# A change to a kernel

A Trainium2 kernel in raw Bass. Each change is traced through the code before it is run; then its result is given, and at the end why.

## The inputs

From the reference program:

~~~python
D_MODEL = 1024
BATCH = 1
SEQ = 1024
DEPTH = 1
HEAD_DIM = 64
A_HEADS = 8
A_KV = 2
A_REP = A_HEADS // A_KV
A_WINDOW = 128
A_BLOCK = 128
B_HEADS = 8
B_KV = 2
B_REP = B_HEADS // B_KV
CMP_LEN = 32
CMP_STRIDE = 16
CMP_HIDDEN = 256
SEL_BLOCK = 64
SEL_TOPN = 16
SEL_Q_CHUNK = 64
B_WINDOW = 512
B_WIN_BLOCK = 128
N_BUCKETS = 32
MAX_EXACT = 16
MAX_DIST = 128
TOTAL_HEADS = A_HEADS + B_HEADS
N_GROUPS = 4
EXPERTS_PER_GROUP = 8
N_EXPERTS = N_GROUPS * EXPERTS_PER_GROUP
TOP_K_IN_GROUP = 2
EXPERT_FF = 512
MOE_BLOCK = 128
RMS_EPS = 1e-5
NEG = -1e30
FORCE = 1e9
A_QW = A_HEADS * HEAD_DIM
A_KVW = A_KV * HEAD_DIM
B_QW = B_HEADS * HEAD_DIM
B_KVW = B_KV * HEAD_DIM
IN_SIZES = (A_QW, A_KVW, A_KVW, B_QW, B_KVW, B_KVW, B_KVW, B_KVW, B_KVW, B_KVW, 3 * B_HEADS, 2 * D_MODEL)
IN_COLS = sum(IN_SIZES)
kernel_name = "hybrid_swa_sink_nsa_hier_moe"
_drawn_inputs = setup_inputs
def setup_inputs(seed: int = 0) -> dict:
    key = jax.random.key(seed)
    keys = iter(jax.random.split(key, 24))
    nrm = lambda shape, scale: jax.random.normal(next(keys), shape, jnp.float32) * scale
    L = DEPTH
    return {
        "x": nrm((BATCH, SEQ, D_MODEL), 1.0),
        "rel_bias": nrm((N_BUCKETS, TOTAL_HEADS), 0.5),
        "norm_mix": 1.0 + nrm((L, D_MODEL), 0.1),
        "w_in": nrm((L, D_MODEL, IN_COLS), D_MODEL ** -0.5),
        "a_sinks": nrm((L, A_HEADS), 0.5),
        "cmp_pos_k": nrm((L, CMP_LEN, HEAD_DIM), 0.5),
        "cmp_w1_k": nrm((L, CMP_LEN * HEAD_DIM, CMP_HIDDEN), (CMP_LEN * HEAD_DIM) ** -0.5),
        "cmp_w2_k": nrm((L, CMP_HIDDEN, HEAD_DIM), CMP_HIDDEN ** -0.5),
        "cmp_pos_v": nrm((L, CMP_LEN, HEAD_DIM), 0.5),
        "cmp_w1_v": nrm((L, CMP_LEN * HEAD_DIM, CMP_HIDDEN), (CMP_LEN * HEAD_DIM) ** -0.5),
        "cmp_w2_v": nrm((L, CMP_HIDDEN, HEAD_DIM), CMP_HIDDEN ** -0.5),
        "w_br_a": nrm((L, A_QW, D_MODEL), A_QW ** -0.5),
        "w_br_b": nrm((L, B_QW, D_MODEL), B_QW ** -0.5),
        "w_out": nrm((L, D_MODEL, D_MODEL), D_MODEL ** -0.5),
        "norm_ffn": 1.0 + nrm((L, D_MODEL), 0.1),
        "w_group": nrm((L, D_MODEL, N_GROUPS), D_MODEL ** -0.5),
        "b_group": nrm((L, N_GROUPS), 0.01),
        "w_expert": nrm((L, D_MODEL, N_EXPERTS), D_MODEL ** -0.5),
        "b_expert": nrm((L, N_EXPERTS), 0.01),
        "w1": nrm((L, N_EXPERTS, D_MODEL, EXPERT_FF), D_MODEL ** -0.5),
        "w3": nrm((L, N_EXPERTS, D_MODEL, EXPERT_FF), D_MODEL ** -0.5),
        "w2": nrm((L, N_EXPERTS, EXPERT_FF, D_MODEL), EXPERT_FF ** -0.5),
        "norm_final": 1.0 + nrm((D_MODEL,), 0.1),
    }
def setup_inputs(seed=0):
    import zlib
    import numpy as np
    out = dict(_drawn_inputs(seed))
    spreads = {}
    factors = {'a_sinks': 6.97, 'b_group': 3.968, 'b_expert': 4.384}
    for name, (base, spread) in spreads.items():
        noise = np.random.default_rng([zlib.crc32(name.encode()), seed]).standard_normal(out[name].shape)
        drawn = base * np.exp(spread * noise) if base else spread * noise
        out[name] = __import__('jax').numpy.asarray(drawn.astype(out[name].dtype))
    for name, factor in factors.items():
        out[name] = (out[name] * factor).astype(out[name].dtype)
    return out
~~~

## The kernel

This version passes the check below. Parts that the changes do not touch are left out, as marked.

~~~python
from contextlib import ExitStack
import numpy as np
import concourse.bass as bass
from concourse import mybir
F32 = mybir.dt.float32
BF16 = mybir.dt.bfloat16
I32 = mybir.dt.int32
ALU = mybir.AluOpType
ACT = mybir.ActivationFunctionType
X = mybir.AxisListType.X
P = 128
SEQ = 1024
D = 1024
DH = 64
# ... lines 15 to 17 left out
NE = 32
NG = 4
EPG = NE // NG
# ... lines 21 to 28 stand in the diff
SC = DH ** -0.5
GELU_C = 0.7978845608028654
# ... lines 31 to 56 left out
def build(nc, t, out):
    ctx = ExitStack()
    def sb(name, shape, dt=F32):
        return ctx.enter_context(nc.sbuf_tensor(name, shape, dt))
    def sem(name):
        return ctx.enter_context(nc.semaphore(name))
    def scratch(name, shape, dt=F32):
        return nc.dram_tensor(name, shape, dt, kind="Internal").ap()
# ... lines 65 to 71 stand in the diff
    BA = sb("BA", [P, 25600])
    def wa(a, b, pat=None, /, **kw):
        v = WA[:, a:b]
        return v.rearrange(pat, **kw) if pat else v
    def ba(a, b, pat=None, /, **kw):
        v = BA[:, a:b]
        return v.rearrange(pat, **kw) if pat else v
    hnT = wa(0, 8192, "p (k t) -> p k t", k=KT)
# ... lines 80 to 83 left out
    no_row = wa(20480, 20992).bitcast(I32)
# ... lines 85 to 88 left out
    xt = [wa(10496 + 1024 * i, 11520 + 1024 * i) for i in range(5)] + [wa(22528, 23552), wa(23552, 24576), ba(13312, 14336)]
# ... lines 90 to 97 left out
    xs = ba(17408, 19456, "p (b n) -> p b n", b=2)
    ws = ba(19456, 25600, "p (s k n) -> p s k n", s=6, k=KT)
    pT = ba(7168, 22528, "p (s g r t) -> p s g r t", s=15, g=2, r=REP)
    PB = ba(22528, 25600, "p (b n) -> p b n", b=3)
    SLOT0 = {"S": 0, "W": 8, "A": 13}
    wout = ba(0, 8192, "p (k n) -> p k n", k=KT)
    mT = ba(8192, 16384, "p (t k n) -> p t k n", t=TT, k=KT)
# ... lines 105 to 109 left out
    ident = sb("ident", [P, P])
    tri = sb("tri", [P, P], BF16)
    ones = sb("ones", [P, P], BF16)
    winmask = sb("winmask", [P, P], BF16)
    cmpmask = sb("cmpmask", [P, TT, 64], BF16)
    gT = sb("gT", [P, KT])
# ... lines 116 to 125 left out
    eps_t = sb("eps_t", [P, 1])
    stat = sb("stat", [P, 3, TT])
    rowok = sb("rowok", [P, 1])
    mx = sb("mx", [P, 4, 8])
    ngm = sb("ngm", [P, 4, 2])
    den = sb("den", [P, 4, 8])
    esk = sb("esk", [P, 4, 2])
    rin = sb("rin", [P, 4, 8])
# ... lines 134 to 140 stand in the diff
        kz_zero bias_ps bias_vec bias_out bias_in dve_step pool_step xblk_done hid_ps gelu_act gelu_dve cmp_ps cmp_done
# ... lines 142 to 149 stand in the diff
    w_in_k = w_in.rearrange("(k p) n -> p k n", p=P)
    blocks = [("kc", BKC, BKC + 64), ("vc", BVC, BVC + 64)]
# ... lines 152 to 185 left out
    NS = len(slots)
    def slot(s):
# ... lines 188 to 193 stand in the diff
    for n, u in enumerate(units):
        spent += unit_cost(u)
# ... lines 196 to 201 left out
                tile_done_at.setdefault(n, []).append(step_no // KT - 1)
        steps_at.append(here)
# ... lines 204 to 218 stand in the diff
    fjunk = wa(16384, 17408)
    slot_at = [(wa, 0), (wa, 12288), (ba, 12288)]
    W1 = [at(o, o + 4096, "p (k n) -> p k n", k=KT) for at, o in slot_at]
    W3 = [at(o + 4096, o + 8192, "p (k n) -> p k n", k=KT) for at, o in slot_at]
    W2 = [at(o + 8192, o + 12288, "p (k n) -> p k n", k=4) for at, o in slot_at]
    NW = len(slot_at)
# ... lines 225 to 241 left out
    entry = small[:, 368:496].bitcast(I32).rearrange("p (t n) -> p t n", t=TT)
    slotx_i = small[:, 496:512].bitcast(I32).rearrange("p (t c) -> p t c", c=2)
    cnt_i = ba(5312, 5344).bitcast(I32)
    nblk_i = ba(5344, 5376).bitcast(I32)
    starts_f = ba(5376, 5376 + NE + 1)
    base32 = ba(5440, 5472)
    moved = ba(5472, 5488)
    reach, far, block_row, number = ba(5504, 5536), ba(5536, 5537), ba(5537, 5538), ba(5538, 5539)
    block_row_i = BA[0:1, 5540:5540 + P].bitcast(I32)
# ... lines 251 to 261 stand in the diff
    rbias = ba(24320, 24356)
    junk2 = ba(24576, 25600)
    wdiag = ba(24576, 25600, "p (j c n) -> p j c n", j=TT // 2, c=2)
# ... lines 265 to 271 stand in the diff
            src = t[name].rearrange(order, p=P)[bass.ds(e, 1)].rearrange("e p k n -> (e p) k n")
            sp.dma_start(dst[par][:, :, :], src).then_inc(S[f"we{3 * par + j}"], 16)
    def summed(i):
        return fin_h[:, i, :] if i % 2 else PS[:, i:i + 2, :].rearrange("p a n -> p (a n)")
    def store_out(sp, i):
        sp.wait_ge(S["comb_done"], i + 1)
# ... lines 278 to 287 left out
    def evacuate(eng, name, c, h, bank, copy):
        ps = PS[:, bank, :]
        tk = 512 * h
        if name in ("kc", "vc"):
            w = "kv".index(name[0])
            cut = 1 if h == 0 else 0
            for g in range(2):
                src = ps[DH * g:DH * g + DH, :]
# ... lines 296 to 322 left out
    def _(sp):
# ... lines 324 to 361 left out
        sp.wait_ge(S["xs_ready"], TT)
        for wi in range(2):
            gate_weights(wi)
        sp.wait_ge(S["kz_zero"], 1)
# ... lines 366 to 369 left out
        for n in range(NGT):
            dt, j, hf = n // 4, n // 2 % 2, n % 2
            sp.wait_ge(S["gate_act"], n + 1)
            sp.dma_start(gates_d[dt, :, j, 512 * hf:512 * hf + 512], gst[:, n % 2, :]).then_inc(S[f"gst{n % 2}"], 16)
# ... lines 374 to 380 stand in the diff
        for b in range(2):
            sp.wait_ge(S[f"gst{b}"], 16 * NGT // 2)
        for dt in range(KT):
# ... lines 384 to 387 left out
            for j in range(2):
                for g in range(2):
                    sp.dma_start(wbr[DH * g:DH * g + DH, b, 4 * j:4 * j + 4, :],
                                 wbr_d[j][g, :, :, P * dt:P * dt + P]).then_inc(S[f"m_in{b}"], 16)
            sp.dma_start(gin[:, b, :, :], gates_d[dt]).then_inc(S[f"m_in{b}"], 16)
            if dt == 2:
                sp.wait_ge(S["t_done"], len(groups))
# ... lines 395 to 404 stand in the diff
            if i >= 2:
                sp.wait_ge(S["h2_done"], i - 1)
# ... lines 407 to 411 left out
            if i >= 1:
                sp.wait_ge(S["h2_done"], i)
                sp.dma_start(h2_d[P * (i - 1):P * i, :], h2[:, (i - 1) % 2, :]).then_inc(S[f"h2_st{(i - 1) % 2}"], 16)
                store_normed(i - 1)
        sp.wait_ge(S["h2_done"], TT)
        sp.dma_start(h2_d[SEQ - P:SEQ, :], h2[:, (TT - 1) % 2, :]).then_inc(S[f"h2_st{(TT - 1) % 2}"], 16)
# ... lines 418 to 422 left out
        load_expert(sp, 2, 2, rows_first=True)
        sp.wait_ge(S["routed"], 1)
        def reload(e, par):
            used = sp.value_load(starts_i[0:1, bass.ds(e - NW + 1, 1)], min_val=1, max_val=MAXB)
# ... lines 427 to 441 left out
    def _(pe):
# ... lines 443 to 445 left out
        pe.wait_ge(S["const_ready"], 1)
        def turn_tokens(i):
            pe.wait_ge(S["xs_ready"], i + 1)
            if i >= 2:
                pe.wait_ge(S["hnT_done"], i - 1)
            for k in range(KT):
# ... lines 452 to 457 stand in the diff
            pe.wait_ge(S["xblk_done"], w + 1)
# ... lines 459 to 464 left out
        for j, (name, c, h) in enumerate(jobs):
            evacuated(j)
            if j in (0, 2):
                pe.wait_ge(S["hnT_done"], 4 if j == 0 else TT)
# ... lines 469 to 506 left out
        def scores(u):
# ... lines 508 to 523 left out
            if br == "A":
                for g in range(2):
                    rows = slice(DH * g, DH * g + DH)
# ... lines 527 to 532 left out
            else:
                w = 1 if br == "S" else 2
                for a in range(0, n, 512):
                    e = min(n, a + 512)
                    for g in range(2):
                        rows, bank = slice(DH * g, DH * g + DH), 2 * ((u + g) % 2) + a // 512
# ... lines 539 to 542 left out
        def turn(u):
            i, br, h, kbs = units[u]
            pe.wait_ge(S["scaled"], u + 1)
            for n in range(first_group[u], first_group[u + 1]):
                if n >= 2:
                    pe.wait_ge(S["evac_act" if n % 2 == 0 else "evac_dve"], n // 2)
                for m, (g, kb) in enumerate(groups[n][1]):
                    if br == "A":
                        src = PB[:, u % 3, P * (len(kbs) * g + kb):P * (len(kbs) * g + kb) + P]
                    elif br == "C":
                        src = pc[:, 2 * kb:2 * kb + 2, :]
                    else:
                        src = PB[:, u % 3, P * kb:P * kb + P]
                    mm = pe.transpose(PS[:, 4 + n % 2, P * m:P * m + P], src, ident[:, :])
                mm.then_inc(S["t_done"], 1)
        def values(i, br):
# ... lines 559 to 569 left out
            else:
                bank, w = 7, "ASW".index(br)
# ... lines 572 to 653 left out
        for i in range(TT):
            if i >= 2:
                pe.wait_ge(S["h2_done"], i - 1)
# ... lines 657 to 663 left out
                router(i - 1)
# ... lines 665 to 685 stand in the diff
        pe.wait_ge(S["x_blk"], 16)
        turn_rows()
# ... lines 688 to 727 stand in the diff
            i = 2 * j
            pe.wait_ge(S[f"fin_in{i}"], 16)
            for n in range(2):
                cols = slice(512 * n, 512 * n + 512)
                pe.matmul(PS[:, 2 * j + n, :], ident[:, :], fin_h[:, i, cols], start=True, stop=False)
# ... lines 733 to 737 left out
            mm.then_inc(S["fin_ps"], 1)
    @block.scalar
# ... lines 740 to 746 stand in the diff
            act.wait_ge(S["act_step"], i + 1)
            nc.scalar.activation(stat[:, 1, i:i + 1], stat[:, 0, i:i + 1], ACT.Sqrt, bias=eps_t[:, :],
                                 scale=1.0 / D).then_inc(S["std_done"], 1)
        for j, (name, c, h) in enumerate(jobs):
# ... lines 751 to 755 left out
            if j in (15, 23):
                w = 0 if j == 15 else 1
                act.wait_ge(S["gelu_arg"], w + 1)
# ... lines 759 to 769 left out
        def exponential(n):
# ... lines 771 to 784 left out
            else:
                src = PS[:, s0:s0 + 2, :].rearrange("p a n -> p (a n)")[:, 0:nk]
# ... lines 787 to 819 left out
        for i in range(TT + 1):
# ... lines 821 to 827 left out
            if i < TT:
                act.wait_ge(S["h2_done"], i + 1)
                nc.scalar.activation(junk2[:, :], h2[:, i % 2, :], ACT.Square,
                                     accum_out=stat[:, 0, i:i + 1]).then_inc(S["act_step"], 1)
                act.wait_ge(S["act_step"], TT + i + 1)
# ... lines 833 to 864 stand in the diff
                act.wait_ge(S["comb_sum"], i // 2 + 1)
            else:
                act.wait_ge(S["fin_ps"], i // 2 + 1)
            nc.scalar.activation(fjunk[:, :], summed(i), ACT.Square,
                                 accum_out=stat[:, 0, i:i + 1]).then_inc(S["act_step"], 1)
            act.wait_ge(S["act_step"], 2 * TT + i + 1)
            nc.scalar.activation(stat[:, 1, i:i + 1], stat[:, 0, i:i + 1], ACT.Sqrt, bias=eps_t[:, :],
                                 scale=1.0 / D).then_inc(S["comb_std"], 1)
    @block.vector
    def _(dve):
        steps = [0]
        def step(ins):
            steps[0] += 1
# ... lines 878 to 897 stand in the diff
            dve.tensor_tensor(xblk[:, :, :, :], src, pos[:, w, :].unsqueeze(2).unsqueeze(3).to_broadcast([P, 16, 2, NB]),
                              ALU.add).then_inc(S["xblk_done"], 1)
# ... lines 900 to 910 left out
                dve.tensor_scalar(nsink[:, :, :], sinks[:, :, :], -1.0, None, ALU.mult).then_inc(S["nsink_done"], 1)
# ... lines 912 to 925 left out
                dve.tensor_tensor(gel[:, 0, :], gel[:, 0, :], gel[:, 2, :], ALU.mult).then_inc(S["gelu_arg"], 1)
# ... lines 927 to 1032 left out
        def choose(m):
# ... lines 1034 to 1042 left out
            dve.tensor_tensor(assign[:, NE * m:NE * m + NE], onehot[:, m, 0, :], onehot[:, m, 1, :], ALU.add) \
                .then_inc(S["assigned"], 1)
            step(dve.tensor_tensor(hit[:, m:m + 1], onehot[:, m, 0, 0:1], onehot[:, m, 1, 0:1], ALU.add))
        def place(m):
            dve.wait_ge(S["route_ps"], m + 1)
            step(dve.tensor_tensor(row32, next_row, PS[:, 7, 0:NE], ALU.add))
            dve.tensor_scalar(sel[:, m, :], sel_no, row32[:, 0:1], hit[:, m:m + 1], ALU.is_equal, ALU.mult) \
                .then_inc(S["sel_done"], 1)
            step(dve.tensor_tensor(next_row, next_row, PS[:, 7, NE:2 * NE], ALU.add))
# ... lines 1052 to 1058 stand in the diff
        dve.wait_ge(S["wr_ready"], 1)
        dve.wait_ge(S["tables"], 1)
        for i in range(TT + 1):
# ... lines 1062 to 1066 left out
            if i < TT:
# ... lines 1068 to 1073 left out
                src = PS[:, 2 * (i % 2):2 * (i % 2) + 2, :].rearrange("p a n -> p (a n)")
                dve.scalar_tensor_tensor(h2[:, i % 2, :], src, 0.5, xr[:, i % 2, :], ALU.mult, ALU.add) \
                    .then_inc(S["h2_done"], 1)
                dve.wait_ge(S["h2_std"], i + 1)
                dve.wait_ge(S["h2_done"], i + 1)
                step(dve.reciprocal(stat[:, 2, i:i + 1], stat[:, 1, i:i + 1]))
                dve.scalar_tensor_tensor(mT[:, i, :, :], h2[:, i % 2, :].rearrange("p (n k) -> p k n", k=KT),
                                         stat[:, 2, i:i + 1], gff.rearrange("p (n k) -> p k n", k=KT),
                                         ALU.mult, ALU.mult).then_inc(S["hn2_done"], 1)
# ... lines 1083 to 1090 stand in the diff
            dst = starts_f[:, 1:NE + 1] if k == 4 else sums[1 - k % 2][:, 16:48]
            step(dve.tensor_tensor(dst, src[:, 16:48], src[:, 16 - far_by:48 - far_by], ALU.add))
        step(dve.tensor_copy(starts_i[:, :], starts_f[:, :]))
        dve.sem_inc(S["routed"], 1)
        step(dve.tensor_tensor(G4[3][:, :, :], lgs[:, :, 0:NG], top[:, 0, :].unsqueeze(2).to_broadcast([P, TT, NG]), ALU.subtract))
        dve.tensor_tensor(G8[4], top[:, 2, :], top[:, 1, :], ALU.subtract).then_inc(S["route_arg"], 1)
# ... lines 1097 to 1099 left out
        dve.scalar_tensor_tensor(block_row, number, float(SLOTS), far, ALU.mult, ALU.add).then_inc(S["row_col"], 1)
        dve.wait_ge(S["row_ps"], 1)
        dve.tensor_copy(block_row_i, PS[0:1, 6, 0:P]).then_inc(S["row_tab"], 1)
# ... lines 1103 to 1106 left out
        dve.tensor_tensor(slots_i[:, :, :].rearrange("p c t -> p t c"), moved.rearrange("p (t c) -> p t c", c=2), slot_f,
                          ALU.add).then_inc(S["slots_done"], 1)
        dve.wait_ge(S["route_exp"], 1)
        step(dve.tensor_reduce(G8[6], G4[4][:, :, :], X, ALU.add))
        step(dve.scalar_tensor_tensor(G8[7], G8[5], 1.0, G8[6], ALU.add, ALU.mult))
        step(dve.reciprocal(tokw[:, 0, :], G8[7]))
        step(dve.tensor_tensor(tokw[:, 1, :], tokw[:, 0, :], G8[5], ALU.mult))
        for j in range(TT // 2):
# ... lines 1115 to 1134 stand in the diff
                return
            dve.wait_ge(S[f"fin_in{i}"], 16)
# ... lines 1137 to 1139 left out
            dve.scalar_tensor_tensor(fin_h[:, i, :], fin_y[:, i, 1, :], tokw[:, 1, i:i + 1], fin_h[:, i, :],
                                     ALU.mult, ALU.add).then_inc(S["comb_sum"], 1)
        for n in range(TT + 1):
# ... lines 1143 to 1147 left out
            dve.wait_ge(S["comb_std"], i + 1)
            step(dve.reciprocal(stat[:, 2, i:i + 1], stat[:, 1, i:i + 1]))
            dve.scalar_tensor_tensor(fin_h[:, i, :], summed(i), stat[:, 2, i:i + 1], gfin[:, :],
                                     ALU.mult, ALU.mult).then_inc(S["comb_done"], 1)
    @block.gpsimd
    def _(pool):
        steps = [0]
        def step(ins):
            steps[0] += 1
# ... lines 1157 to 1164 stand in the diff
        step(g.memset(rowok[:, :], 1.0))
        step(g.memset(cmpmask[:, :, :], 0.0))
        step(g.affine_select(out=ident[:, :], in_=ident[:, :], compare_op=ALU.not_equal, fill=1.0, base=0,
                             pattern=[[-1, P]], channel_multiplier=1))
        pool.sem_inc(S["const_ready"], 1)
        for dst, src in SMALL:
# ... lines 1171 to 1177 stand in the diff
        step(g.affine_select(out=winmask[:, :], in_=winmask[:, :], compare_op=ALU.is_gt, fill=8 * NEG, base=0,
                        pattern=[[1, P]], channel_multiplier=-1))
        step(g.affine_select(out=rowok[:, :], in_=rowok[:, :], compare_op=ALU.is_ge, fill=0.0, base=-31,
                        pattern=[[0, 1]], channel_multiplier=1))
        g.affine_select(out=cmpmask[:, :, :], in_=cmpmask[:, :, :], compare_op=ALU.is_ge, fill=8 * NEG, base=-31,
                        pattern=[[P, TT], [-16, 64]], channel_multiplier=1).then_inc(S["masks_ready"], 1)
# ... lines 1184 to 1200 left out
        pool.dma_start(gff_k, t["norm_ffn"].rearrange("(k p) -> p k", p=P),
                       allow_slow_non_contiguous=True).then_inc(S["wr_in"], 16)
        pool.dma_start(wr[:, :, 0:NG], t["w_group"].rearrange("(k p) n -> p k n", p=P)).then_inc(S["wr_in"], 16)
        pool.dma_start(wr[:, :, NG:NG + NE], t["w_expert"].rearrange("(k p) n -> p k n", p=P)).then_inc(S["wr_in"], 16)
        pool.dma_start(rbias[:, 0:NG], t["b_group"].partition_broadcast(P)).then_inc(S["wr_in"], 16)
        pool.dma_start(rbias[:, NG:NG + NE], t["b_expert"].partition_broadcast(P)).then_inc(S["wr_in"], 16)
        step(g.iota(rev4, [[-1, NG]], base=NG, channel_multiplier=0, allow_small_or_imprecise_dtypes=True))
# ... lines 1208 to 1221 stand in the diff
            .then_inc(S["wr_ready"], 1)
        def scatter_ids(i):
            pool.wait_ge(S["slotx_done"], i + 1)
            for c in range(2):
                g.indirect_dma_start(ids_d[:, :], bass.IndirectOffsetOnAxis(ap=slotx_i[:, i, c:c + 1], axis=0),
                                     entry[:, i, :], None).then_inc(S["scattered"], 16)
        pool.wait_ge(S["zero_done"], 16 * (ZPARTS + 1))
        for i in range(TT - 2):
            scatter_ids(i)
# ... lines 1231 to 1259 stand in the diff
            for c in range(2):
                g.indirect_dma_start(fin_y[:, i, c, :], None, rows_d[0:MAXB * SLOTS, :],
                                     bass.IndirectOffsetOnAxis(ap=slots_i[:, c, i:i + 1], axis=0)).then_inc(S[f"g_in{i}"], 16)
# ... lines 1263 to 1273 left out
    arrays.update(bucket_hot=hot, distance_mask=mask)
# ... lines 1275 to 1282 left out
~~~

## The check

Each version is built for the chip and then run in the instruction-level simulator with its race detector on. The run must end, and the outputs must be finite and agree with the reference within bounds. A version can fail by a data race, a semaphore race, a deadlock, NaN or inf, wrong values, a read of memory that it has not written, or a refusal by the build. The simulator fills memory that was never written with NaN and refuses most reads of bytes that still belong to an earlier tile. The race detector takes semaphore waits and drains, with what follows from them, as order. Queue order serves between TensorE's matmuls and transposes, except in the row-tile case below; on another engine it does not order a compute instruction's write after an earlier compute instruction's read, whatever the distance. It also counts as data races, when nothing orders them, two engines on one PSUM bank and 32-partition quadrant, reads included; two matmuls from different row tiles of one tiling mode into one bank and quadrant; and two Pool instructions in which different Q7 cores both read or both write the same 16 partitions, the cores being counted from each operand's start partition. A wait on an engine's compute instruction covers its earlier compute instructions. Most reads of SBUF or PSUM bytes last written under another tensor's name are refused, padding included.

## Change 1, to the kernel above

~~~diff
--- before.py
+++ after.py
@@ -21,8 +21,9 @@
 FF = 512
 TT = SEQ // P
 KT = D // P
-SLOTS = 64
-MAXB = NE + 2 * SEQ // SLOTS
+SLOTS = 32
+MAXB = 2 * NE + 2 * SEQ // SLOTS - 2
+FIRST = 2 * SLOTS
 ENTRY = 16
 EPS = 1e-5
 NEG = -1e30
@@ -65,7 +66,7 @@
     rvec_d = scratch("rvec_d", (16, P, RV))
     h2_d = scratch("h2_d", (SEQ, D))
     rows_d = scratch("rows_d", (MAXB * SLOTS, D))
-    hn_d = scratch("hn_d", (2 * SEQ, D // 2))
+    hn_d = scratch("hn_d", (SEQ, D))
     ids_d = scratch("ids_d", ((NE + 1) * SEQ, ENTRY), I32)
     gates_d = scratch("gates_d", (KT, P, 2, SEQ))
     WA = sb("WA", [P, 24576])
@@ -134,7 +135,7 @@
     slots_i = sb("slots_i", [P, 2, TT], I32)
     tokw = sb("tokw", [P, 2, TT])
     starts_i = sb("starts_i", [P, NE + 1], I32)
-    ids = sb("ids", [P, 2], I32)
+    ids = sb("ids", [P, 4], I32)
     PS = ctx.enter_context(nc.psum_tensor("PS", [P, 8, 512], F32))
     names = """small_in gT_in x_in0 x_in1 x_in2 x_in3 x_in4 x_in5 x_in6 x_in7 const_ready std_done xs_ready xT_ps hnT_done
         w_in0 w_in1 w_in2 w_in3 w_in4 w_in5 vg_in w1_in0 w1_in1 proj_ps proj_act proj_dve
@@ -142,8 +143,8 @@
         s_ready front exp_done back scaled t_done evac_act evac_dve pv_done o_evac
         m_in0 m_in1 merge_ps gate_act merge_dve wout_in gff_in xr_in0 xr_in1 out_ps h2_done h2_std
         hn2_done h2T_ps h2T_done log_ps log_done zero_done routed scattered hn_st ids_in rows_due row_col row_ps row_tab ids_held slotx_done slots_done wr_in
-        we0 we1 we2 we3 we4 we5 we6 we7 we8 x_blk x_tr xT_evac mm1 mm3 tanh_done hid_done hT_ps hT_done y_ps y_evac y_st
-        g_in0 g_in1 fin_in0 fin_in1 fin_in2 fin_in3 fin_in4 fin_in5 fin_in6 fin_in7 g_in2 g_in3 g_in4 g_in5 g_in6 g_in7 comb_std comb_done out_st0 out_st1 act_step h2_st0 h2_st1 gate_in gw_in0 gw_in1 gst0 gst1 hu_done loop_left gelu_arg tanh_gates nsink_done comb_sum gfin_in assigned wdiag_done fin_ps wr_ready sel_done first_ps first_ids route_arg route_exp route_ps masks_ready tables y_free""".split()
+        we0 we1 we2 we3 we4 we5 we6 we7 we8 x_blk x_tr xT_evac mm13 tanh_done hid_done hT_ps hT_done y_ps y_evac y_st
+        g_in0 g_in1 fin_in0 fin_in1 fin_in2 fin_in3 fin_in4 fin_in5 fin_in6 fin_in7 g_in2 g_in3 g_in4 g_in5 g_in6 g_in7 comb_std comb_done out_st0 out_st1 act_step h2_st0 h2_st1 gate_in gw_in0 gw_in1 gst0 gst1 hu_done loop_left gelu_arg tanh_gates nsink_done comb_sum gfin_in assigned wdiag_done fin_ps eps_ready wr_ready sel_done first_ps first_ids turn_due route_arg route_exp route_ps masks_ready tables y_free""".split()
     S = {n: sem(n) for n in names}
     block = ctx.enter_context(nc.Block())
     w_in = t["w_in"]
@@ -188,6 +189,7 @@
         return slots[s] if 0 <= s < NS else []
     NGT = 4 * KT
     ZPARTS = 8
+    ZROWS = MAXB * SLOTS * D // (512 * P)
     steps_at, tile_done_at = [], {}
     whole = sum(unit_cost(u) for u in units[:-4])
     spent, step_no = 0.0, 0
@@ -204,15 +206,15 @@
     assert step_no == NGT * KT
     def groups_before(n, parity):
         return (n + 1 - parity) // 2
-    xin = ba(8192, 8704)
-    xT = ba(9216, 9728, "p (k n) -> p k n", k=KT)
-    xT_out = xT.rearrange("p (h c) n -> p c h n", h=2)
-    xT_ps = PS[:, 7, :].rearrange("p (c h n) -> p c h n", c=4, h=2)
-    th = ba(9728, 9984)
-    hu = ba(9984, 10240)
-    hv = ba(10240, 10496)
-    hT = ba(10496, 10752, "p (j n) -> p j n", j=2)
-    ysb = ba(10752, 11264)
+    xin = BA[0:SLOTS, 8192:9216]
+    xT = ba(9216, 9472, "p (k n) -> p k n", k=KT)
+    xT_ps = PS[:, 7, 0:KT * SLOTS].rearrange("p (k n) -> p k n", k=KT)
+    th = BA[0:FIRST, 9728:9984]
+    hu = BA[FIRST:2 * FIRST, 9984:10240]
+    hv = BA[0:FIRST, 10240:10496]
+    hT = ba(10496, 10624, "p (j n) -> p j n", j=2)
+    hT_ps = PS[:, 2, 0:2 * FIRST].rearrange("p (j n) -> p j n", j=2)
+    ysb = BA[0:SLOTS, 10752:11776]
     fin_h = ba(12288, 20480, "p (t n) -> p t n", t=TT)
     fin_y = wa(0, 16384, "p (t k n) -> p t k n", t=TT, k=2)
     gfin = ba(20480, 21504)
@@ -251,11 +253,11 @@
     spread = ba(640, 1152, "p (j n) -> p j n", n=NE)
     assign = sb("assign", [P, 2 * P], BF16)
     gates_flat = gates[:, :, :].rearrange("p t n -> p (t n)")
-    sel_no = gates_flat[:, 0:SLOTS]
+    sel_no = gates_flat[:, 0:FIRST]
     hit = gates_flat[:, 64:72]
     gff_k = gates_flat[:, 72:80]
-    tok_f = gates_flat[:, 80:112].rearrange("p (h m c) -> p h m c", h=2, c=2)
-    tok = winmask[:, 0:32].rearrange("p (h m c) -> p h m c", h=2, c=2)
+    tok_f = gates_flat[:, 80:96].rearrange("p (m c) -> p m c", c=2)
+    tok = winmask[:, 0:16].rearrange("p (m c) -> p m c", c=2)
     sel = cmpmask[:, :, :]
     sums = [gates_flat[:, 96:144], gates_flat[:, 144:192]]
     wr = ba(23552, 24320, "p (k n) -> p k n", k=KT)
@@ -265,7 +267,7 @@
     def load_expert(sp, e, par, used=None, rows_first=False):
         for j, (name, dst, k) in enumerate((("w1", W1, KT), ("w3", W3, KT), ("w2", W2, 4))):
             if used is not None:
-                sp.wait_ge(S[("mm1", "mm3", "y_ps")[j]], used)
+                sp.wait_ge(S[("mm13", "mm13", "y_ps")[j]], used)
             if rows_first and j == 1:
                 sp.wait_ge(S["x_blk"], 16)
             order = "e (k p) n -> e p k n" if name == "w2" else "e (p k) n -> e p k n"
@@ -374,7 +376,7 @@
             if hf == 1 and n // 2 + 2 < 2 * KT:
                 gate_weights(n // 2 + 2)
             if n < ZPARTS:
-                a, e = MAXB * n // ZPARTS, MAXB * (n + 1) // ZPARTS
+                a, e = ZROWS * n // ZPARTS, ZROWS * (n + 1) // ZPARTS
                 sp.dma_start(rows_z[:, a:e, :], no_row.bitcast(F32).unsqueeze(1).to_broadcast([P, e - a, 512])) \
                     .then_inc(S["zero_done"], 16)
         wbr_d = [t[n].rearrange("(g r d) n -> g d r n", g=2, r=REP) for n in ("w_br_a", "w_br_b")]
@@ -395,10 +397,9 @@
                 sp.wait_ge(S["pv_done"], len(pv_order))
                 sp.dma_start(wout[:, :, :], t["w_out"].rearrange("(k p) n -> p k n", p=P)).then_inc(S["wout_in"], 16)
                 sp.dma_start(gff, t["norm_ffn"].partition_broadcast(P)).then_inc(S["gff_in"], 16)
-        hn_rows = hn_d.rearrange("(t h) n -> t (h n)", h=2)
         def store_normed(i):
             sp.wait_ge(S["hn2_done"], i + 1)
-            sp.dma_start(hn_rows[P * i:P * i + P, :], mT[:, i, :, :].rearrange("p k n -> p (k n)")) \
+            sp.dma_start(hn_d[P * i:P * i + P, :], mT[:, i, :, :].rearrange("p k n -> p (k n)")) \
                 .then_inc(S["hn_st"], 16)
         sp.wait_ge(S["merge_ps"], 2 * KT)
         for i in range(TT):
@@ -452,6 +453,8 @@
                 mm = pe.transpose(PS[:, 4 + 2 * (i % 2) + k // 4, P * (k % 4):P * (k % 4) + P],
                                   xs[:, i % 2, P * k:P * k + P], ident[:, :])
             mm.then_inc(S["xT_ps"], 1)
+        for _ in range(14):
+            pe.transpose(PS[:, 0, 0:P], ident[:, :], ident[:, :])
         for i in range(4):
             turn_tokens(i)
         def hidden(w):
@@ -665,21 +668,27 @@
             project(i, 1, range(KT // 2, KT)).then_inc(S["out_ps"], 1)
         def first_rows(m):
             pe.wait_ge(S["sel_done"], m + 1)
-            for h in range(2):
-                mm = pe.matmul(PS[DH * h:DH * h + DH, 0, 0:2], sel[:, m, :], tok[:, h, m, :],
-                               start=(m == 0), stop=(m == TT - 1), skip_group_check=True)
-            return mm
+            return pe.matmul(PS[0:FIRST, 0, 0:2], sel[:, m, :], tok[:, m, :],
+                             start=(m == 0), stop=(m == TT - 1), skip_group_check=True)
+        def keep_busy(count):
+            for _ in range(count):
+                pe.transpose(PS[:, 1, 0:P], ident[:, :], ident[:, :])
+        pe.wait_ge(S["h2_done"], TT - 1)
+        keep_busy(8)
         turn_summed(TT - 1)
         rank(TT - 2)
+        keep_busy(5)
         router(TT - 1)
-        pe.wait_ge(S["h2_done"], TT - 1)
         for m in range(TT - 1):
             first_rows(m)
+        keep_busy(24)
         rank(TT - 1)
         first_rows(TT - 1).then_inc(S["first_ps"], 1)
+        pe.wait_ge(S["h2_done"], TT)
+        keep_busy(10)
         def turn_rows():
-            for c in range(4):
-                mm = pe.transpose(PS[:, 7, P * c:P * c + P], xin[:, P * c:P * c + P], ident[:, :])
+            for k in range(KT):
+                mm = pe.transpose(xT_ps[:, k, :], xin[:, P * k:P * k + P], ident[0:SLOTS, 0:SLOTS])
             mm.then_inc(S["x_tr"], 1)
         pe.sem_inc(S["x_tr"], 1)
         pe.wait_ge(S["slotx_done"], TT)
@@ -688,40 +697,56 @@
         pe.wait_ge(S["row_col"], 1)
         pe.transpose(PS[0:1, 6, 0:P], block_row, ident[:, :]).then_inc(S["row_ps"], 1)
         pe.wait_ge(S["routed"], 1)
-        def expert(e, nth, par):
-            lo = pe.value_load(starts_i[0:1, bass.ds(e, 1)], min_val=0, max_val=MAXB)
-            hi = pe.value_load(starts_i[0:1, bass.ds(e + 1, 1)], min_val=1, max_val=MAXB)
-            landed = pe.snap(nth * 16)
-            with pe.Fori(lo, hi) as b:
-                rows_in = pe.snap(b * 16 + 32)
-                pe.wait_ge(S["xT_evac"], b + 1)
-                for bank, w in ((0, W1), (1, W3)):
-                    pe.wait_ge(S[f"we{3 * par + bank}"], landed)
-                    for k in range(KT):
-                        for h in range(2):
-                            mm = pe.matmul(PS[DH * h:DH * h + DH, bank, 0:256], xT[:, k, :],
-                                           w[par][:, k, 256 * h:256 * h + 256], start=(k == 0), stop=(k == KT - 1))
-                    mm.then_inc(S["mm1" if bank == 0 else "mm3"], 1)
-                halves = [pe.snap(b * 2 + 1), pe.snap(b * 2 + 2)]
-                pe.wait_ge(S["x_blk"], rows_in)
-                turn_rows()
-                for j in range(2):
-                    pe.wait_ge(S["hid_done"], halves[j])
-                    pe.transpose(PS[:, 2 + 2 * j, 0:P], hv[:, P * j:P * j + P], ident[:, :]).then_inc(S["hT_ps"], 1)
-                pe.wait_ge(S[f"we{3 * par + 2}"], landed)
-                for j in range(2):
-                    pe.wait_ge(S["hT_done"], halves[j])
-                    for h in range(2):
-                        for n in range(2):
-                            mm = pe.matmul(PS[DH * n:DH * n + DH, 3, :], hT[:, j, SLOTS * h:SLOTS * h + SLOTS],
-                                           W2[par][:, 2 * h + j, 512 * n:512 * n + 512],
-                                           start=(j == 0 and h == 0), stop=(j == 1 and h == 1))
-                mm.then_inc(S["y_ps"], 1)
-        with pe.Fori(0, NE // NW) as e3:
+        def hidden_sums(b, par, landed):
+            pe.wait_ge(S["xT_evac"], pe.snap(b + 1))
+            for n in range(2):
+                pe.wait_ge(S[f"we{3 * par + n}"], landed)
+            for k in range(KT):
+                for q in range(4):
+                    w = (W1, W3)[q // 2][par]
+                    mm = pe.matmul(PS[SLOTS * q:SLOTS * q + SLOTS, 0, 0:256], xT[:, k, :],
+                                   w[:, k, 256 * (q % 2):256 * (q % 2) + 256], start=(k == 0), stop=(k == KT - 1))
+            mm.then_inc(S["mm13"], 1)
+            pe.wait_ge(S["x_blk"], pe.snap(b * 16 + 32))
+            pe.sem_inc(S["turn_due"], 1)
+            turn_rows()
+        def put_out(n_done, par, landed):
+            pe.wait_ge(S["hT_done"], n_done)
+            pe.wait_ge(S["y_evac"], n_done)
+            pe.wait_ge(S[f"we{3 * par + 2}"], landed)
+            for j in range(2):
+                for h in range(2):
+                    for n in range(4):
+                        mm = pe.matmul(PS[SLOTS * n:SLOTS * n + SLOTS, 3, 0:256], hT[:, j, SLOTS * h:SLOTS * h + SLOTS],
+                                       W2[par][:, 2 * h + j, 256 * n:256 * n + 256],
+                                       start=(j == 0 and h == 0), stop=(j == 1 and h == 1))
+            mm.then_inc(S["y_ps"], 1)
+        def turn_hidden(b):
+            pe.wait_ge(S["hid_done"], pe.snap(b + 1))
+            pe.sem_inc(S["turn_due"], 1)
+            for j in range(2):
+                mm = pe.transpose(hT_ps[:, j, :], hv[:, P * j:P * j + P], ident[0:FIRST, 0:FIRST])
+            mm.then_inc(S["hT_ps"], 1)
+        def expert(e, par, landed, landed_before):
+            lo = pe.value_load(starts_i[0:1, bass.ds(e, 1)], min_val=0, max_val=MAXB - 2)
+            hi = pe.value_load(starts_i[0:1, bass.ds(e + 1, 1)], min_val=2, max_val=MAXB)
+            hidden_sums(lo, par, landed)
+            if landed_before is not None:
+                put_out(lo, (par - 1) % NW, landed_before)
+            turn_hidden(lo)
+            with pe.Fori(lo + 1, hi) as b:
+                hidden_sums(b, par, landed)
+                put_out(b, par, landed)
+                turn_hidden(b)
+        for e in range(NW):
+            expert(e, e, 16, None if e == 0 else 16)
+        with pe.Fori(1, NE // NW) as e3:
             for par in range(NW):
-                expert(e3 * NW + par, e3 + 1, par)
+                expert(e3 * NW + par, par, pe.snap(e3 * 16 + 16), pe.snap(e3 * 16 if par == 0 else e3 * 16 + 16))
         for e in range(NE - NE % NW, NE):
-            expert(e, e // NW + 1, e % NW)
+            expert(e, e % NW, 16 * (e // NW + 1), 16 * ((e - 1) // NW + 1))
+        total = pe.value_load(starts_i[0:1, NE:NE + 1], min_val=2 * NE, max_val=MAXB)
+        put_out(total, (NE - 1) % NW, 16 * ((NE - 1) // NW + 1))
         pe.wait_ge(S["loop_left"], 1)
         pe.wait_ge(S["wdiag_done"], TT)
         for j in range(TT // 2):
@@ -740,7 +765,8 @@
     def _(act):
         act.dma_start(gT[:, :], t["norm_mix"].rearrange("(k p) -> p k", p=P), allow_slow_non_contiguous=True) \
             .then_inc(S["gT_in"], 16)
-        act.wait_ge(S["const_ready"], 1)
+        act.wait_ge(S["eps_ready"], 1)
+        nc.scalar.activation(esk[:, 0, 0:1], eps_t[:, :], ACT.Sqrt)
         for i in range(TT):
             act.wait_ge(S[f"x_in{i}"], 16)
             nc.scalar.activation(xsq, xt[i], ACT.Square, accum_out=stat[:, 0, i:i + 1]).then_inc(S["act_step"], 1)
@@ -833,32 +859,36 @@
                 nc.scalar.activation(stat[:, 1, i:i + 1], stat[:, 0, i:i + 1], ACT.Sqrt, bias=eps_t[:, :],
                                      scale=1.0 / D).then_inc(S["h2_std"], 1)
         act.wait_ge(S["x_tr"], 2)
-        nc.scalar.copy(xT_out, xT_ps).then_inc(S["xT_evac"], 1)
+        nc.scalar.copy(xT, xT_ps).then_inc(S["xT_evac"], 1)
         act.wait_ge(S["route_arg"], 1)
         nc.scalar.activation(G4[4][:, :, :], G4[3][:, :, :], ACT.Exp)
         nc.scalar.activation(G8[5][:, :], G8[4][:, :], ACT.Exp).then_inc(S["route_exp"], 1)
         act.wait_ge(S["routed"], 1)
-        total = act.value_load(starts_i[0:1, NE:NE + 1], min_val=NE, max_val=MAXB)
+        total = act.value_load(starts_i[0:1, NE:NE + 1], min_val=2 * NE, max_val=MAXB)
+        act.sem_inc(S["y_evac"], 1)
+        act.sem_inc(S["y_st"], 16)
         def gate_and_rows(b):
-            act.wait_ge(S["mm1"], b + 1)
-            nc.scalar.activation(th[:, :], PS[:, 0, 0:256], ACT.Tanh, scale=0.5).then_inc(S["tanh_done"], 1)
+            act.wait_ge(S["mm13"], b + 1)
+            nc.scalar.activation(th, PS[0:FIRST, 0, 0:256], ACT.Tanh, scale=0.5).then_inc(S["tanh_done"], 1)
             act.wait_ge(S["x_tr"], b + 3)
-            act.wait_ge(S["mm3"], b + 1)
-            nc.scalar.copy(xT_out, xT_ps).then_inc(S["xT_evac"], 1)
-        def put_rows(b):
-            act.wait_ge(S["y_ps"], b + 1)
-            nc.scalar.copy(ysb[:, :], PS[:, 3, :]).then_inc(S["y_evac"], 1)
-            act.wait_ge(S["y_evac"], b + 1)
-            for n in range(2):
-                act.dma_start(rows_d[bass.ds(b * SLOTS, SLOTS), 512 * n:512 * n + 512],
-                              ysb[DH * n:DH * n + DH, :]).then_inc(S["y_st"], 16)
+            nc.scalar.copy(xT, xT_ps).then_inc(S["xT_evac"], 1)
+        def put_rows(n_done, first):
+            act.wait_ge(S["y_ps"], n_done)
+            for n in range(4):
+                y = nc.scalar.copy(ysb[:, 256 * n:256 * n + 256], PS[SLOTS * n:SLOTS * n + SLOTS, 3, 0:256])
+            y.then_inc(S["y_evac"], 1)
+            act.wait_ge(S["y_evac"], n_done + 1)
+            act.dma_start(rows_d[bass.ds(first, SLOTS), :], ysb).then_inc(S["y_st"], 16)
         gate_and_rows(0)
-        put_rows(0)
-        with act.Fori(1, total) as b:
-            gate_and_rows(b)
-            act.wait_ge(S["y_st"], act.snap(b * 32))
-            put_rows(b)
-        act.wait_ge(S["y_st"], act.snap(total * 32))
+        gate_and_rows(1)
+        put_rows(1, 0)
+        with act.Fori(1, act.snap(total - 1)) as b:
+            gate_and_rows(act.snap(b + 1))
+            act.wait_ge(S["y_st"], act.snap(b * 16 + 16))
+            put_rows(act.snap(b + 1), act.snap(b * SLOTS))
+        act.wait_ge(S["y_st"], act.snap(total * 16))
+        put_rows(total, act.snap(total * SLOTS - SLOTS))
+        act.wait_ge(S["y_st"], act.snap(total * 16 + 16))
         act.sem_inc(S["loop_left"], 1)
         for i in range(TT):
             if i % 2:
@@ -878,20 +908,27 @@
             ins.then_inc(S["dve_step"], 1)
             dve.wait_ge(S["dve_step"], steps[0])
         dve.wait_ge(S["gT_in"], 16)
-        for i in range(TT + 1):
-            if i < TT:
-                dve.wait_ge(S["std_done"], i + 1)
-                step(dve.reciprocal(stat[:, 2, i:i + 1], stat[:, 1, i:i + 1]))
-                if i >= 2:
-                    dve.wait_ge(S["xT_ps"], i - 1)
-                dve.tensor_scalar(xs[:, i % 2, :], xt[i], stat[:, 2, i:i + 1], None, ALU.mult) \
-                    .then_inc(S["xs_ready"], 1)
+        def scale_tokens(i):
+            dve.wait_ge(S["std_done"], i + 1)
+            step(dve.reciprocal(stat[:, 2, i:i + 1], stat[:, 1, i:i + 1]))
+            if i >= 2:
+                dve.wait_ge(S["xT_ps"], i - 1)
+            dve.tensor_scalar(xs[:, i % 2, :], xt[i], stat[:, 2, i:i + 1], None, ALU.mult).then_inc(S["xs_ready"], 1)
+        def take_tokens(m):
+            dve.wait_ge(S["xT_ps"], m + 1)
+            src = PS[:, 4 + 2 * (m % 2):6 + 2 * (m % 2), :].rearrange("p a (k n) -> p (a k) n", n=P)
+            dve.tensor_tensor(hnT[:, :, P * m:P * m + P], src, gT[:, :].unsqueeze(2).to_broadcast([P, KT, P]),
+                              ALU.mult).then_inc(S["hnT_done"], 1)
+        for i in range(4):
+            scale_tokens(i)
             if i >= 1:
-                m = i - 1
-                dve.wait_ge(S["xT_ps"], m + 1)
-                src = PS[:, 4 + 2 * (m % 2):6 + 2 * (m % 2), :].rearrange("p a (k n) -> p (a k) n", n=P)
-                dve.tensor_tensor(hnT[:, :, P * m:P * m + P], src, gT[:, :].unsqueeze(2).to_broadcast([P, KT, P]),
-                                  ALU.mult).then_inc(S["hnT_done"], 1)
+                take_tokens(i - 1)
+        take_tokens(3)
+        for i in range(4, TT):
+            scale_tokens(i)
+            if i >= 5:
+                take_tokens(i - 1)
+        take_tokens(TT - 1)
         def blocks_plus_pos(w):
             b = c2[:, w, 0, 0:1]
             src = bass.AP(b.tensor, b.offset, [list(b.ap[0]), [2, 16], [SEQ, 2], [16, NB]])
@@ -1052,7 +1089,10 @@
             step(dve.tensor_tensor(pick, onehot[:, m, :, :], row32.unsqueeze(1).to_broadcast([P, 2, NE]), ALU.mult))
             if m == TT - 1:
                 dve.wait_ge(S["first_ps"], 1)
-                dve.tensor_scalar(ids[:, 1:2], PS[:, 0, 0:1], PS[:, 0, 1:2], None, ALU.add).then_inc(S["first_ids"], 1)
+                for n in range(2):
+                    rows = slice(SLOTS * n, SLOTS * n + SLOTS)
+                    dve.tensor_scalar(ids[0:SLOTS, 2 + n:3 + n], PS[rows, 0, 0:1], PS[rows, 0, 1:2], None, ALU.add) \
+                        .then_inc(S["first_ids"], 1)
             step(dve.tensor_reduce(slot_f[:, m, :], pick, X, ALU.add))
             dve.tensor_copy(slotx_i[:, m, :], slot_f[:, m, :]).then_inc(S["slotx_done"], 1)
         dve.wait_ge(S["gff_in"], 16)
@@ -1083,8 +1123,8 @@
         place(TT - 1)
         dve.wait_ge(S["tables"], 2)
         step(dve.scalar_tensor_tensor(cnt_i, next_row, float(SLOTS - 1), first_row, ALU.add, ALU.subtract))
-        step(dve.tensor_scalar(nblk_i, cnt_i, 6, None, ALU.arith_shift_right))
-        step(dve.tensor_scalar(sums[0][:, 16:48], nblk_i, 1, None, ALU.max))
+        step(dve.tensor_scalar(nblk_i, cnt_i, 5, None, ALU.arith_shift_right))
+        step(dve.tensor_scalar(sums[0][:, 16:48], nblk_i, 2, None, ALU.max))
         step(dve.memset(starts_f[:, 0:1], 0.0))
         for k in range(5):
             src, far_by = sums[k % 2], 2 ** k
@@ -1115,20 +1155,16 @@
             for c in range(2):
                 dve.tensor_scalar(wdiag[:, j, c, :], ident[:, :], tokw[:, c, 2 * j:2 * j + 1], None, ALU.mult) \
                     .then_inc(S["wdiag_done"], 1)
-        total = dve.value_load(starts_i[0:1, NE:NE + 1], min_val=NE, max_val=MAXB)
+        total = dve.value_load(starts_i[0:1, NE:NE + 1], min_val=2 * NE, max_val=MAXB)
         with dve.Fori(0, total) as b:
+            dve.wait_ge(S["mm13"], b + 1)
             dve.wait_ge(S["tanh_done"], b + 1)
-            dve.scalar_tensor_tensor(hu[:, :], th[:, :], 1.0, PS[:, 0, 0:256], ALU.add, ALU.mult).then_inc(S["hu_done"], 1)
+            dve.scalar_tensor_tensor(hu, th, 1.0, PS[0:FIRST, 0, 0:256], ALU.add, ALU.mult).then_inc(S["hu_done"], 1)
             dve.wait_ge(S["hu_done"], b + 1)
-            dve.wait_ge(S["mm3"], b + 1)
-            halves = [dve.snap(b * 2 + 1), dve.snap(b * 2 + 2)]
-            for j in range(2):
-                part = slice(P * j, P * j + P)
-                dve.scalar_tensor_tensor(hv[:, part], hu[:, part], 0.5, PS[:, 1, part], ALU.mult, ALU.mult) \
-                    .then_inc(S["hid_done"], 1)
-            for j in range(2):
-                dve.wait_ge(S["hT_ps"], halves[j])
-                dve.tensor_copy(hT[:, j, :], PS[:, 2 + 2 * j, 0:P]).then_inc(S["hT_done"], 1)
+            dve.scalar_tensor_tensor(hv, hu, 0.5, PS[FIRST:2 * FIRST, 0, 0:256], ALU.mult, ALU.mult) \
+                .then_inc(S["hid_done"], 1)
+            dve.wait_ge(S["hT_ps"], b + 1)
+            dve.tensor_copy(hT, hT_ps).then_inc(S["hT_done"], 1)
         dve.wait_ge(S["gfin_in"], 16)
         def add_rows(i):
             if i % 2 == 0:
@@ -1157,8 +1193,8 @@
             ins.then_inc(S["pool_step"], 1)
             pool.wait_ge(S["pool_step"], steps[0])
         g = nc.gpsimd
+        g.memset(eps_t[:, :], EPS).then_inc(S["eps_ready"], 1)
         step(g.memset(ident[:, :], 0.0))
-        step(g.memset(eps_t[:, :], EPS))
         step(g.memset(ones[:, :], 1.0))
         step(g.memset(tri[:, :], 1.0))
         step(g.memset(winmask[:, :], 0.0))
@@ -1171,7 +1207,7 @@
             pool.dma_start(dst, src, allow_slow_non_contiguous=True).then_inc(S["small_in"], 16)
         step(g.memset(kcz[:, :], 0.0))
         step(g.memset(vcz[:, :], 0.0))
-        g.memset(no_row, 2 * SEQ).then_inc(S["kz_zero"], 1)
+        g.memset(no_row, SEQ).then_inc(S["kz_zero"], 1)
         pool.wait_ge(S["kz_zero"], 1)
         step(g.affine_select(out=tri[:, :], in_=tri[:, :], compare_op=ALU.is_gt, fill=0.0, base=0,
                         pattern=[[1, P]], channel_multiplier=-1))
@@ -1208,14 +1244,13 @@
         step(g.iota(rev32, [[-1, NE]], base=NE, channel_multiplier=0, allow_small_or_imprecise_dtypes=True))
         step(g.iota(first_row, [[SEQ, NE]], base=0, channel_multiplier=0, allow_small_or_imprecise_dtypes=True))
         step(g.iota(next_row, [[SEQ, NE]], base=0, channel_multiplier=0, allow_small_or_imprecise_dtypes=True))
-        step(g.iota(sel_no, [[1, SLOTS]], base=0, channel_multiplier=0, allow_small_or_imprecise_dtypes=True))
-        step(g.iota(tok_f[:, :, :, 0], [[1, 2], [0, TT]], base=0, channel_multiplier=2, allow_small_or_imprecise_dtypes=True))
-        step(g.iota(tok_f[:, :, :, 1], [[0, 2], [2 * P, TT]], base=0, channel_multiplier=0,
-                    allow_small_or_imprecise_dtypes=True))
+        step(g.iota(sel_no, [[1, FIRST]], base=0, channel_multiplier=0, allow_small_or_imprecise_dtypes=True))
+        step(g.iota(tok_f[:, :, 0], [[0, TT]], base=0, channel_multiplier=1, allow_small_or_imprecise_dtypes=True))
+        step(g.iota(tok_f[:, :, 1], [[P, TT]], base=0, channel_multiplier=0, allow_small_or_imprecise_dtypes=True))
         step(g.tensor_copy(tok, tok_f))
         for buf in sums:
             step(g.memset(buf[:, 0:16], 0.0))
-        g.iota(entry, [[2 * P, TT], [1, ENTRY]], base=0, channel_multiplier=2).then_inc(S["tables"], 1)
+        g.iota(entry, [[P, TT], [0, ENTRY]], base=0, channel_multiplier=1).then_inc(S["tables"], 1)
         pool.wait_ge(S["tables"], 1)
         pool.wait_ge(S["wr_in"], 80)
         g.tensor_tensor(wr[:, :, 0:NG + NE], wr[:, :, 0:NG + NE], gff_k.unsqueeze(2).to_broadcast([P, KT, NG + NE]), ALU.mult) \
@@ -1231,29 +1266,34 @@
         pool.wait_ge(S["out_ps"], TT)
         g.iota(number, [[0, 1]], base=0, channel_multiplier=1, allow_small_or_imprecise_dtypes=True).then_inc(S["tables"], 1)
         scatter_ids(TT - 2)
-        pool.wait_ge(S["first_ids"], 1)
+        pool.wait_ge(S["first_ids"], 2)
         pool.wait_ge(S["hn_st"], 16 * TT)
-        g.indirect_dma_start(xin[:, :], None, hn_d[:, :], bass.IndirectOffsetOnAxis(ap=ids[:, 1:2], axis=0)) \
+        g.indirect_dma_start(xin, None, hn_d[:, :], bass.IndirectOffsetOnAxis(ap=ids[0:SLOTS, 2:3], axis=0)) \
             .then_inc(S["x_blk"], 16)
         scatter_ids(TT - 1)
+        pool.wait_ge(S["x_tr"], 2)
+        g.indirect_dma_start(xin, None, hn_d[:, :], bass.IndirectOffsetOnAxis(ap=ids[0:SLOTS, 3:4], axis=0)) \
+            .then_inc(S["x_blk"], 16)
         pool.wait_ge(S["scattered"], 16 * 2 * TT)
         def load_ids(row):
-            for n in range(2):
-                pool.dma_start(ids[SLOTS * n:SLOTS * n + SLOTS, 0:1], ids_d[bass.ds(row, SLOTS), n:n + 1],
-                               allow_slow_non_contiguous=True).then_inc(S["ids_in"], 16)
+            pool.dma_start(ids[0:SLOTS, 0:1], ids_d[bass.ds(row, SLOTS), 0:1],
+                           allow_slow_non_contiguous=True).then_inc(S["ids_in"], 16)
         pool.wait_ge(S["row_tab"], 1)
-        load_ids(pool.value_load(block_row_i[0:1, 1:2], min_val=0, max_val=NE * SEQ))
-        total = pool.value_load(starts_i[0:1, NE:NE + 1], min_val=NE, max_val=MAXB)
-        with pool.Fori(1, total + 1) as b:
-            pool.wait_ge(S["ids_in"], pool.snap(b * 32))
+        load_ids(pool.value_load(block_row_i[0:1, 2:3], min_val=0, max_val=NE * SEQ))
+        total = pool.value_load(starts_i[0:1, NE:NE + 1], min_val=2 * NE, max_val=MAXB)
+        pool.wait_ge(S["ids_in"], 16)
+        g.tensor_copy(ids[0:SLOTS, 1:2], ids[0:SLOTS, 0:1]).then_inc(S["ids_held"], 1)
+        with pool.Fori(2, total + 1) as b:
+            pool.wait_ge(S["ids_held"], pool.snap(b - 1))
+            load_ids(pool.value_load(block_row_i[0:1, bass.ds(b + 1, 1)], min_val=0, max_val=NE * SEQ))
             pool.wait_ge(S["x_tr"], pool.snap(b + 1))
             pool.sem_inc(S["rows_due"], 1)
-            g.tensor_copy(ids[:, 1:2], ids[:, 0:1]).then_inc(S["ids_held"], 1)
-            pool.wait_ge(S["ids_held"], b)
+            g.indirect_dma_start(xin, None, hn_d[:, :], bass.IndirectOffsetOnAxis(ap=ids[0:SLOTS, 1:2], axis=0),
+                                 bounds_check=SEQ - 1, oob_is_err=False).then_inc(S["x_blk"], 16)
+            pool.wait_ge(S["ids_in"], pool.snap(b * 16))
+            pool.wait_ge(S["x_blk"], pool.snap(b * 16 + 16))
             pool.sem_inc(S["rows_due"], 1)
-            g.indirect_dma_start(xin[:, :], None, hn_d[:, :], bass.IndirectOffsetOnAxis(ap=ids[:, 1:2], axis=0),
-                                 bounds_check=2 * SEQ - 1, oob_is_err=False).then_inc(S["x_blk"], 16)
-            load_ids(pool.value_load(block_row_i[0:1, bass.ds(b + 1, 1)], min_val=0, max_val=NE * SEQ))
+            g.tensor_copy(ids[0:SLOTS, 1:2], ids[0:SLOTS, 0:1]).then_inc(S["ids_held"], 1)
         pool.wait_ge(S["slots_done"], 1)
         pool.wait_ge(S["loop_left"], 1)
         for i in range(TT):
~~~

### Trace

1. The hunks, in order.
- Constants: `SLOTS` 32, `MAXB` = 64+64−2 = 126, `FIRST` = 64.
- `hn_d` becomes (1024, 1024); `ids` gets four columns; semaphores `mm13`, `eps_ready`, `turn_due` replace `mm1`, `mm3`.
- `ZROWS` = 126·32·1024/(512·128) = 63, used for the zeroing of `rows_z`.
- New views: `xin`, `ysb` on partitions 0–31; `th`, `hv` on 0–63; `hu` on 64–127; `xT_ps` bank 7; `hT_ps` bank 2, columns 0:128.
- `sel_no`, `tok_f`, `tok` resized; `load_expert` waits on `mm13`; `store_normed` writes `hn_d` directly.
- PE: 14 filler transposes into bank 0; `first_rows` is one matmul; `keep_busy` writes bank 1; the expert loop is pipelined.
- ACT: early `Sqrt` into `esk`; `gate_and_rows`, `put_rows` reworked.
- DVE: token loop reordered; `first_ids` counts 2; shift 5, minimum two blocks; expert loop.
- Pool: `eps_ready`, iotas, two first gathers, reordered id loop.

2. Early fillers. The 14 transposes into `PS[:, 0, 0:P]` follow `pe.wait_ge(S["const_ready"], 1)`, so `ident` is written; the next bank 0 writers are on TensorE. The ACT write to `esk[:, 0, 0:1]` reads `eps_t` after `eps_ready`, and its wait on `act_step` 1 covers that earlier instruction before `esk` is reused. The DVE order `scale_tokens(0..3)`, `take_tokens(3)`, `scale_tokens(4)` needs `xT_ps` 4, which `turn_tokens(0..3)` gives without needing `xs_ready` 5. No cycle arises.

3. `keep_busy` on bank 1. DVE reads banks `2 * (i % 2)` onward: tile 6 uses banks 0–1, tile 7 banks 2–3. `h2_done` 7 precedes `keep_busy(8)`, so tile 6's read is finished. `first_rows` writes bank 0, also behind that wait. The bodies of `turn_summed`, `rank` and `router` are left out.

4. Zeroing. In the passing code MAXB = 64 and 64·64·1024/(512·128) = 64, so the formula agrees with the old constant. 63 rows split as 0:7, 7:15, …, 55:63. `rows_z` itself is left out. Block count: 32 experts at two blocks hold 2048 slots; one expert with 1024 tokens takes 32 blocks; the total stays under 126, and `block_row_i` index `total + 1` ≤ 127 fits 128.

5. `xin` and `x_blk`. Gather 0 gives 16; the pre-loop `turn_rows` gives `x_tr` 2 (after `sem_inc` 1). Gather 1 waits `x_tr` 2 and gives 32. `hidden_sums(0)` waits `x_blk` 32 and gives `x_tr` 3. Pool trip b=2 waits `x_tr` 3, gathers block 2, reaches 48. `hidden_sums(total−1)` waits 16·total+16, given by trip b=total. Each gather follows the transposes of the previous block, so one gather is in flight at a time.

6. `ids`. `load_ids` in trip b overwrites column 0 after `ids_held` b−1, the copy that read it. The copy into column 1 waits `ids_in` 16b (pre-loop 16, trip 2 gives 32) and `x_blk` 16b+16, the gather that read column 1. Both hazards are covered.

7. Bank 7 and `xT`. Does `turn_rows` in `hidden_sums(b)` overwrite `xT_ps` under ACT's copy? It follows `xT_evac` b+1, the copy of block b. ACT's copy of block b+1 waits `x_tr` b+3, a TensorE instruction after block b's matmuls on `xT`. Ordered both ways.

8. Bank 0 in the expert loop. `hidden_sums(b+1)` follows `turn_hidden(b)`, whose `hid_done` b+1 covers both DVE reads; those follow `tanh_done` b+1. ACT's tanh reads quadrants 0–1 and DVE's first read waits for it. ACT's tanh(b+1) rewrites `th` after `mm13` b+2, behind `hid_done` b+1. For block 0, DVE's `first_ids` reads precede `slotx_done` 8, which PE waits for. The four q outputs start at partitions 0, 32, 64, 96, each in its own quadrant with its own `start`, and K is 128, so no row tiles differ.

9. DVE operands. `hu` (64–127) is computed from SBUF `th` (0–63) and one PSUM input; `hv` (0–63) from SBUF `hu` and `PS[64:128]`. Each instruction has one SBUF input and one PSUM input, so the equal-start check on two SBUF inputs, in the Trainium skill's "VectorE: DVE Perf Modes", is not met. On a 64-partition move between halves the Trainium skill does not say. `hv` rewrite for b+1 follows `mm13` b+2, after the transposes of b.

10. Layout. `hv` partition 32h+s holds hidden columns 256h…; `hT[:, j, 32h:32h+32]` is hidden 256h+128j, matching `W2[:, 2h+j]`. Bank 3 quadrant n holds output columns 256n; ACT copies it to `ysb[:, 256n:]`. `tok` values p ≤127 and 128m ≤ 896 are exact in bf16. `entry` is 128t+p. The values line up.

11. Bank 2 and `hT`. `turn_hidden(b)` follows `put_out(b)`, which waited `hT_done` b; for block 0 `h2_done` 8 came earlier. DVE's copy into `hT` waits `hT_ps` b+1, behind the matmuls that read block b−1.

12. Bank 3 and `y_evac`. ACT adds 1 by `sem_inc`; `put_out(1)` waits 1, `put_out(n)` waits n, which is the copy of block n−2. `put_rows(1, 0)` waits `y_ps` 1, copies, increments to 2 and waits 2. Is there a cycle? `gate_and_rows(b+1)` needs `mm13` b+2 and `x_tr` b+4 from `hidden_sums(b+1)`, which needs `xT_evac` b+2 from `gate_and_rows(b)`; `put_out(b+1)` needs `put_rows(b)`, issued before. None.

13. `y_st` and `ysb`. The `sem_inc` gives 16, store 0 gives 32; trip b=1 waits 32 before rewriting `ysb`; the last waits are 16·total and 16·total+16. `put_rows(1, 0)` has no wait on 16 before its DMA: can the engine increment and the DMA increment be confused? No wait for 16 exists, the `sem_inc` is executed by the sequencer before the DMA is issued, and 32 needs both. The Trainium skill's "DMA: Bandwidth & Descriptors" advises a dedicated DMA semaphore at 0 on first use; this breaks that advice without giving a wait that two increment sets can meet.

14. Weight reload. `reload(e)` uses `starts_i[e − 2]`, the end of expert e−3: `mm13` at that count frees W1 and W3, `y_ps` frees W2 through the deferred `put_out(lo)` in expert e−2, which needs only experts e−3 and e−2. `landed_before` for e=3 is 16, e=4 is 32, e=30 is 160 (expert 29, tenth load), e=31 is 176. All match. The calls to `reload` are left out.

15. Weighing. No printed line yields a certain fault. Open risks are the preloaded `y_st`, the cross-half DVE writes, register use from the many `pe.snap` calls, and unseen uses of bank 1. The riskiest new access is `put_out` rewriting bank 3 while ACT copies the previous block, closed by `pe.wait_ge(S["y_evac"], n_done)`. The forecast is a pass.

Verdict before the run: it passes the check (chance of passing: 62 in 100).

### Result

The version passed the check. It also gave the right result on a Trainium2 chip.

## Why change 1 passed

A near version failed with a data race:

~~~text
RaceCondition: Single-core race (core 0)
WRITE(ids) without proper synchronization with prior op READ(ids) that updates x_blk to 48, but this WRITE only waited on x_blk >= 32.
Prior Instruction I-9599 :  PL DMACopy out=[dt.float32@BA_set+8192:[[25600, 32], [1, 1024]]] in=[dt.float32@hn_d_set:[[1024, 1024], [1, 1024]], dt.int32@ids_set+1:[[4, 32], [1, 1]], R[Pool_val_1023_9597]] queue=qPoolDynamic mode=Copy oob_is_err=False cce_op=AluOpType.bypass single_packet=False ant_dge_precooked=False  update:S[x_blk]+=16
Current Instruction I-9604 :  PL TensorCopy out=[dt.int32@ids_set+1:[[4, 32], [1, 1]]] in=[dt.int32@ids_set:[[4, 32], [1, 1]]]  update:S[ids_held]++1
~~~

From that version to this one (the hunks that bear on the fault; 5 others are left out):

~~~diff
--- before.py
+++ after.py
@@ -1289,4 +1292,5 @@
                                  bounds_check=SEQ - 1, oob_is_err=False).then_inc(S["x_blk"], 16)
             pool.wait_ge(S["ids_in"], pool.snap(b * 16))
+            pool.wait_ge(S["x_blk"], pool.snap(b * 16 + 16))
             pool.sem_inc(S["rows_due"], 1)
             g.tensor_copy(ids[0:SLOTS, 1:2], ids[0:SLOTS, 0:1]).then_inc(S["ids_held"], 1)
~~~

The weakest place was column 1 of `ids` in the Pool loop. The change puts the gather first: `indirect_dma_start` reads `ids[0:SLOTS, 1:2]`, and `g.tensor_copy(ids[0:SLOTS, 1:2], ids[0:SLOTS, 0:1])` rewrites it in the same trip. The deciding rule is the check's: the race detector takes semaphore waits and drains, with what follows from them, as order; on Pool, queue order does not order a compute instruction's write after an earlier indirect DMA's read.

`pool.wait_ge(S["x_blk"], pool.snap(b * 16 + 16))` supplies the order. The two first gathers give 16 and 32, trip b=2 gives 48, and the wait asks for 2·16+16 = 48.

The near version lacks that line. Its message names the pair: gather I-9599 reads `ids_set+1` and raises `x_blk` to 48, while copy I-9604 had waited only for 32. That 32 likely arrives through the wait on `x_tr` 3, which TensorE gives after `b * 16 + 32` in `hidden_sums(0)`.

The kernel before the change held the same kind of copy ahead of the gather. There the wait on `x_tr` b+1 implied `x_blk` 16b, the previous trip's gather. What the near version would do on a chip: not run.

The trace in hindsight. The forecast was right. Step 6 decided it: it tied the copy to "`x_blk` 16b+16, the gather that read column 1". 

Step 15 ranked bank 3 as the riskiest access; the near version failed on `ids`. Steps 3, 4 and 14 rested on left-out lines (`turn_summed`, `rank`, `router`, `rows_z`, the `reload` calls). `turn_due` was listed but not traced; no printed line waits on it.

The build, the simulator and the chip run clear the register, cross-half DVE and bank 1 doubts for this version. Preloading `y_st` departs from the Trainium skill's "DMA: Bandwidth & Descriptors", which wants zero at first DMA use, yet both runs passed.

To carry over. When a change moves the rewrite of an index column to follow the indirect DMA that reads it on the same queue, check that a wait on that DMA's own completion count stands between them. A wait that covered the previous trip's gather falls one gather short.
